# A change to a kernel

A Trainium2 kernel in Tile. Each change is traced through the code before it is run; then its result is given, and at the end why.

## The inputs

From the reference program:

~~~python
D_MODEL = 2048
BATCH = 1
SEQ = 256
DEPTH = 2
N_META = 16
ATTN_HEADS = 16
ATTN_HEAD_DIM = 64
ATTN_WIDTH = ATTN_HEADS * ATTN_HEAD_DIM
Q_BLOCK = 128
CONV_WIDTH = D_MODEL - ATTN_WIDTH
CONV_K = 3
PROJ_WIDTH = 3 * ATTN_WIDTH + ATTN_HEADS + 3 * CONV_WIDTH
S5_GROUP = 16
S5_GROUPS = D_MODEL // S5_GROUP
S5_STATE = 64
S5_MIN_DECAY = 1e-4
S5_DT_MIN = 1e-3
S5_DT_MAX = 1e-1
FFN_HIDDEN = int(math.ceil(8 * D_MODEL / 3 / 256) * 256)
NORM_EPS = 1e-6
N_EVEN = (DEPTH + 1) // 2
N_ODD = DEPTH // 2
kernel_name = "fox_shortconv_s5_hybrid_trunk"
_drawn_inputs = setup_inputs
def setup_inputs(seed: int = 0) -> dict:
    key = jax.random.key(seed)
    ks = jax.random.split(key, 24)
    f32 = jnp.float32
    D = D_MODEL
    def nrm(k, shape, scale):
        return jax.random.normal(k, shape, f32) * scale
    x = nrm(ks[0], (BATCH, SEQ, D), 1.0)
    meta_tokens = nrm(ks[1], (N_META, D), 1.0)
    norm_g = 1.0 + nrm(ks[2], (DEPTH, 4, D), 0.02)
    ab_w_in = nrm(ks[3], (N_EVEN, D, PROJ_WIDTH), D ** -0.5)
    ab_b_f = 3.0 + nrm(ks[4], (N_EVEN, ATTN_HEADS), 0.5)
    ab_conv_w = nrm(ks[5], (N_EVEN, CONV_K, CONV_WIDTH), CONV_K ** -0.5)
    ab_conv_b = nrm(ks[6], (N_EVEN, CONV_WIDTH), 0.02)
    ab_w_o = nrm(ks[7], (N_EVEN, D, D), D ** -0.5)
    s5_a_re = -0.5 + nrm(ks[8], (N_ODD, S5_GROUPS, S5_STATE), 0.01)
    s5_a_im = (jnp.pi * jnp.arange(S5_STATE, dtype=f32))[None, None, :] + nrm(ks[9], (N_ODD, S5_GROUPS, S5_STATE), 0.01)
    s5_log_step = jax.random.uniform(ks[10], (N_ODD, S5_GROUPS), f32, math.log(S5_DT_MIN), math.log(S5_DT_MAX))
    s5_b_re = nrm(ks[11], (N_ODD, S5_GROUPS, S5_STATE, S5_GROUP), (2 * S5_GROUP) ** -0.5)
    s5_b_im = nrm(ks[12], (N_ODD, S5_GROUPS, S5_STATE, S5_GROUP), (2 * S5_GROUP) ** -0.5)
    s5_c_re = nrm(ks[13], (N_ODD, S5_GROUPS, S5_GROUP, S5_STATE), (2 * S5_STATE) ** -0.5)
    s5_c_im = nrm(ks[14], (N_ODD, S5_GROUPS, S5_GROUP, S5_STATE), (2 * S5_STATE) ** -0.5)
    s5_d = nrm(ks[15], (N_ODD, D), 1.0)
    s5_w_glu1 = nrm(ks[16], (N_ODD, D, D), D ** -0.5)
    s5_w_glu2 = nrm(ks[17], (N_ODD, D, D), D ** -0.5)
    ffn_w_gate = nrm(ks[18], (DEPTH, D, FFN_HIDDEN), D ** -0.5)
    ffn_w_up = nrm(ks[19], (DEPTH, D, FFN_HIDDEN), D ** -0.5)
    ffn_w_down = nrm(ks[20], (DEPTH, FFN_HIDDEN, D), FFN_HIDDEN ** -0.5)
    return {"x": x, "meta_tokens": meta_tokens, "norm_g": norm_g,
            "ab_w_in": ab_w_in, "ab_b_f": ab_b_f, "ab_conv_w": ab_conv_w, "ab_conv_b": ab_conv_b, "ab_w_o": ab_w_o,
            "s5_a_re": s5_a_re, "s5_a_im": s5_a_im, "s5_log_step": s5_log_step,
            "s5_b_re": s5_b_re, "s5_b_im": s5_b_im, "s5_c_re": s5_c_re, "s5_c_im": s5_c_im,
            "s5_d": s5_d, "s5_w_glu1": s5_w_glu1, "s5_w_glu2": s5_w_glu2,
            "ffn_w_gate": ffn_w_gate, "ffn_w_up": ffn_w_up, "ffn_w_down": ffn_w_down}
def setup_inputs(seed=0):
    import zlib
    import numpy as np
    out = dict(_drawn_inputs(seed))
    spreads = {}
    factors = {'ab_conv_b': 3.06,
     's5_a_re': 200.0,
     's5_a_im': 38.712,
     's5_log_step': 41.824,
     's5_b_re': 53.968,
     's5_b_im': 53.928,
     's5_c_re': 53.544,
     's5_c_im': 53.76}
    for name, (base, spread) in spreads.items():
        noise = np.random.default_rng([zlib.crc32(name.encode()), seed]).standard_normal(out[name].shape)
        drawn = base * np.exp(spread * noise) if base else spread * noise
        out[name] = __import__('jax').numpy.asarray(drawn.astype(out[name].dtype))
    for name, factor in factors.items():
        out[name] = (out[name] * factor).astype(out[name].dtype)
    return out
~~~

## The kernel

This version passes the check below. Parts that the changes do not touch are left out, as marked.

~~~python
import math
from collections import deque
from contextlib import ExitStack
import concourse.bass as bass
import concourse.tile as tile
from concourse import mybir
from concourse.masks import make_identity
from concourse._compat import with_exitstack
F32 = mybir.dt.float32
F32R = mybir.dt.float32r
BF16 = mybir.dt.bfloat16
I32 = mybir.dt.int32
# ... lines 13 to 15 left out
PSUM = bass.MemoryType.PSUM
DRAM = bass.MemoryType.DRAM
P = 128
D = 2048
KT = D // P
NMETA = 16
NREAL = 256
NT = NMETA + NREAL
HEADS = 16
# ... lines 25 to 31 left out
PAIRS = 64
# ... lines 33 to 55 left out
class Weights:
    def __init__(self, nc, raws, parts):
        self.nc, self.raws, self.parts = nc, raws, parts
        self.plan = []
        self.raw, self.split = {}, {}
        self.nd = self.nh = self.nl = self.at = 0
        self.ahead = SA
    def add(self, src, shape):
        self.plan.append((src, shape))
# ... lines 65 to 76 left out
        t = self.raws.tile([P, CHUNK], F32, tag="raw", name=f"raw{i}")
# ... lines 78 to 83 left out
        self.raw[i] = t
# ... lines 85 to 89 left out
    def _lo(self, i):
        n = math.prod(self.plan[i][1])
        raw, hi = self.raw.pop(i), self.split[i][0]
        lo = self.parts.tile([P, CHUNK], F32R, tag="wlo", name=f"wlo{i}")
        self.nc.vector.tensor_tensor(lo[:, :n], raw[:, :n], hi[:, :n].bitcast(F32), op=ALU.subtract)
# ... lines 95 to 125 left out
):
    nc = tc.nc
    const = ctx.enter_context(tc.tile_pool(name="const", bufs=1))
    keep = ctx.enter_context(tc.tile_pool(name="keep", bufs=1))
    raws = ctx.enter_context(tc.tile_pool(name="raws", bufs=RB))
    parts = ctx.enter_context(tc.tile_pool(name="parts", bufs=WB))
    tmp = ctx.enter_context(tc.tile_pool(name="tmp", bufs=2))
    tiny = ctx.enter_context(tc.tile_pool(name="tiny", bufs=1))
    dram = ctx.enter_context(tc.tile_pool(name="dram", bufs=1, space=DRAM))
    ctx.enter_context(tc.manual_schedule())
    W = Weights(nc, raws, parts)
    def rows(w):
        return w.rearrange("(k p) c -> p k c", p=P)
    w_in = rows(ab_w_in[0])
    def three(base, j, k0):
        v = w_in[:, k0:k0 + 2, base:base + 3 * WIDTH].rearrange("p k (g c) -> p k g c", g=3)
        return v[:, :, :, j * P:(j + 1) * P]
    QKV, BCX = 0, 3 * WIDTH + HEADS
    for c in range(8):
        W.add(three(QKV, 0, 2 * c), (2, 3, P))
    W.add(w_in[:, :, 3 * WIDTH:BCX], (KT, HEADS))
    def tiles3(base, j):
        for g in range(3):
            c0 = base + g * WIDTH + j * P
            for k0 in (0, 8):
                W.add(w_in[:, k0:k0 + 8, c0:c0 + P], (8, P))
    IN_BLOCKS = [b for j in range(6) for b in ((BCX, j), (QKV, j + 1))] + [(QKV, 7), (BCX, 6), (BCX, 7)]
    for base, j in IN_BLOCKS:
        tiles3(base, j)
    def plan_cols(w, kts, c0, n, step=2):
        for k0 in range(kts[0], kts[1], step):
            k1 = min(k0 + step, kts[1])
            W.add(rows(w)[:, k0:k1, c0:c0 + n], (k1 - k0, n))
    for b in range(4):
        plan_cols(ab_w_o[0], (0, KT), b * 512, 512)
    def hidden_blocks(t0, t1):
        return [(a, min(a + 3, t1)) for a in range(t0, t1, 3)]
    def plan_ffn(l):
        for t0, t1 in THIRDS:
            for a, b in hidden_blocks(t0, t1):
                for k0 in range(0, KT, 2):
                    for w in (ffn_w_gate[l], ffn_w_up[l]):
                        W.add(rows(w)[:, k0:k0 + 2, a * P:b * P], (2, (b - a) * P))
            for o in range(4):
                plan_cols(ffn_w_down[l], (t0, t1), o * 512, 512)
    plan_ffn(0)
    GLU_ORDER = [(c, i) for c in range(6) for i in range(2)] + [(6, 0), (7, 0), (6, 1), (7, 1)]
    for a, b in GLU_BLOCKS:
        for c, i in GLU_ORDER:
            W.add(rows((s5_w_glu2, s5_w_glu1)[i][0])[:, 2 * c:2 * c + 2, a * P:b * P], (2, (b - a) * P))
    plan_ffn(1)
    ident = const.tile([P, P], F32, name="ident")
    make_identity(nc, ident)
    mean_w = const.tile([P, P], F32, name="mean_w")
    nc.vector.memset(mean_w, 1.0 / D)
    ones_w = const.tile([P, P], F32, name="ones_w")
    nc.vector.memset(ones_w, 1.0)
    ew = tiny.tile([P, 2], F32, name="ew")
    eps_t, warm_t = ew[:, 0:1], ew[:, 1:2]
    nc.vector.memset(eps_t, EPS)
    hT = keep.tile([P, KT, NT], F32, name="hT")
    xh = keep.tile([P, KT, NT], F32R, name="xh")
    xl = keep.tile([P, KT, NT], F32R, name="xl")
    m = keep.tile([P, KT, NT], F32, name="m")
    m_flat = m.rearrange("p k c -> p (k c)")
    mn = m_flat[:, :2 * D].rearrange("p (a d) -> p a d", a=2)
    act_scope = ExitStack()
    actp = act_scope.enter_context(tc.tile_pool(name="actp", bufs=1))
    ah = actp.tile([P, KT, NT], F32R, name="ah")
    al = actp.tile([P, KT, NT], F32R, name="al")
    a_scope = ExitStack()
    ap1 = a_scope.enter_context(tc.tile_pool(name="ap1", bufs=1))
    ap2 = a_scope.enter_context(tc.tile_pool(name="ap2", bufs=2))
    load_scope = ExitStack()
    ld = load_scope.enter_context(tc.tile_pool(name="ld", bufs=1))
    gn = ld.tile([P, P], F32, name="gn")
    cn = ld.tile([64, P], F32, name="cn")
    nc.scalar.dma_start(out=gn, in_=norm_g.rearrange("i j (k p) -> (i j k) p", p=P))
    def load_x(c0, c1):
        nc.sync.dma_start(out=mn[:, :, c0:c1], in_=x[0].rearrange("(a p) d -> p a d", p=P)[:, :, c0:c1])
    mt = ld.tile([NMETA, D], F32, name="mt")
    nc.sync.dma_start(out=mt, in_=meta_tokens)
    load_x(0, 128)
    nc.scalar.dma_start(out=cn[0:24, :], in_=ab_conv_w[0].rearrange("j (k p) -> (j k) p", p=P))
    nc.scalar.dma_start(out=cn[24:32, :], in_=ab_conv_b[0].rearrange("(k p) -> k p", p=P))
# ... lines 211 to 220 stand in the diff
    load_x(128, 512)
    W.dma(2)
    load_x(512, 1024)
    W.dma(3)
    load_x(1024, 1536)
    W.dma(4)
    load_x(1536, 2048)
    pt = aux()
    nc.tensor.transpose(pt[:, :P], gn, ident)
    nc.vector.tensor_copy(gT, pt[:, :P])
    pt = aux()
    nc.tensor.transpose(pt[:, :32], cn[:32, :], ident[:32, :32])
    nc.vector.tensor_copy(cT, pt[:, :32])
    def gcol(i, j, k):
        c = (i * 4 + j) * KT + k
        return gT[:, c:c + 1]
    def mm3(ps, hi, lo, bh, bl, first, last):
        nc.tensor.matmul(ps, hi, bh, start=first, stop=False)
        nc.tensor.matmul(ps, hi, bl, start=False, stop=False)
        nc.tensor.matmul(ps, lo, bh, start=False, stop=last)
    class Squares:
        def __init__(self, n, direct=2, cols=NT):
            self.n, self.i, self.direct, self.cols = n, 0, direct, cols
            self.acc, self.rest = None, []
        def add(self, src, eng=None):
            eng = eng or nc.gpsimd
            sq = tmp.tile([P, NT], F32, tag="sq", name="sq", bufs=6)
            nc.scalar.activation(sq[:, :self.cols], src, AF.Square)
            if self.i == 0:
                self.acc = tmp.tile([P, NT], F32, tag="sqacc", name="sqacc")
                eng.tensor_copy(self.acc[:, :self.cols], sq[:, :self.cols])
            elif self.i < self.n - self.direct:
                eng.tensor_tensor(self.acc[:, :self.cols], self.acc[:, :self.cols], sq[:, :self.cols], op=ALU.add)
            else:
                self.rest.append(sq)
            self.i += 1
        def root(self, ps):
            parts_ = self.rest[:1] + [self.acc] + self.rest[1:] if self.direct > 1 else [self.acc] + self.rest
            blocks = token_blocks(self.cols)
            nb = len(blocks)
            for i, t in enumerate(parts_):
                for b, (b0, b1, _) in enumerate(blocks):
                    nc.tensor.matmul(ps[:, b:b + 1], t[:, b0:b1], mean_w[:, :1], start=(i == 0 and b == 0),
                                     stop=(i == len(parts_) - 1), skip_group_check=True)
            v = self.v = tmp.tile([P, 4], F32, tag="rv", name="rv")
            nc.scalar.activation(v[:, :nb], ps[:, :nb], AF.Sqrt, bias=eps_t)
            nc.vector.reciprocal(v[:, :nb], v[:, :nb])
        def spread(self, po):
            for b, (b0, b1, k0) in enumerate(token_blocks(self.cols)):
                nc.tensor.matmul(po[:, b0 + k0:b1], self.v[:, b:b + 1].to_broadcast([P, P]), ident[:, k0:], start=True, stop=True)
            return po
        def rsqrt(self, new_bank, tag, in_psum=False):
            self.root(new_bank())
            po = self.spread(new_bank())
            if in_psum:
                return po
            r = tmp.tile([P, NT], F32, tag=tag, name=tag)
            nc.scalar.copy(r[:, :self.cols], po[:, :self.cols])
            return r
    def token_blocks(cols):
        return [(0, 128, 0), (128, 256, 0), (144, 272, 112)][:3 if cols == NT else 2]
    def block(outs, chunks, kt_of, x_h, x_l, total, done, tick):
        seen = 0
        for _ in range(chunks):
            hi, lo = W.next()
            nk = hi.shape[1]
            for o, ps in enumerate(outs):
                for k in range(nk):
                    kt = seen + k
                    cs = slice(o * P, (o + 1) * P)
                    mm3(ps, hi[:, k, cs], lo[:, k, cs], x_h[:, kt_of + kt], x_l[:, kt_of + kt], kt == 0, kt == total - 1)
                if seen + nk == total:
                    done(o)
            seen += nk
            tick()
    def block3(done):
        for o in range(3):
            ps = bank()[:, :NT]
            for k0 in (0, 8):
                hi, lo = W.next()
                for k in range(8):
                    mm3(ps, hi[:, k], lo[:, k], xh[:, k0 + k], xl[:, k0 + k], k0 + k == 0, k0 + k == KT - 1)
                if k0:
                    done(o, ps)
                tick()
    queues = [deque() for _ in range(3)]
    def tick():
        for q in queues:
            if q:
                for f in q.popleft():
                    f()
    def drain():
        while any(queues):
            tick()
    def warm(func):
# ... lines 316 to 322 stand in the diff
        nc.vector.tensor_copy(hT[:, k], pt[:, :NT])
        nc.scalar.activation(xh[:, k], hT[:, k], AF.Identity, scale=gcol(0, 0, k))
        ins.add(hT[:, k])
    def load_lo(k):
        nc.vector.scalar_tensor_tensor(xl[:, k], hT[:, k], gcol(0, 0, k), xh[:, k].bitcast(F32), op0=ALU.mult, op1=ALU.subtract)
    oh = ap1.tile([96, HEADS], BF16, name="oh")
    ident_b = const.tile([P, P], BF16, name="ident_b")
    mask_b = const.tile([P, P], BF16, name="mask_b")
    ones_r = ap1.tile([HEADS, NT], F32, name="ones_r")
    nc.vector.tensor_copy(ident_b, ident)
    nc.gpsimd.memset(mask_b, 0.0)
    nc.gpsimd.affine_select(out=mask_b, in_=mask_b, pattern=[[-1, P]], compare_op=ALU.is_ge, fill=NEG, base=0, channel_multiplier=1)
    nc.gpsimd.memset(ones_r, 1.0)
# ... lines 336 to 350 stand in the diff
        z = ap2.tile([HEADS, NT], F32, tag="fz", name="fz", bufs=1)
        a = ap2.tile([HEADS, NT], F32, tag="fa", name="fa", bufs=1)
        def f1():
            nc.vector.tensor_tensor(z, ps[:HEADS, :NT], r_in["r"][:HEADS], op=ALU.mult)
            nc.vector.tensor_scalar_add(z, z, bf_t)
            nc.vector.scalar_tensor_tensor(a, z, -1.0, z, op0=ALU.mult, op1=ALU.max)
            nc.scalar.activation(a, a, AF.Tanh, scale=0.5)
        def f2():
            nc.vector.tensor_scalar(a, a, 0.5, 0.5, op0=ALU.mult, op1=ALU.add)
            nc.scalar.activation(a, a, AF.Ln)
            warm(AF.Exp)
        def f3():
            nc.vector.scalar_tensor_tensor(z, z, 0.0, a, op0=ALU.min, op1=ALU.add)
# ... lines 364 to 374 stand in the diff
        st = {}
        pv = aux()
        for b, (b0, b1) in enumerate(QB):
            nc.tensor.transpose(pv[:b1 - b0, b * P:(b + 1) * P], v[:, b0:b1], ident)
        vn = ap2.tile([P, 2, P], F32, tag="vn", name="vn", bufs=1)
        for b, (b0, b1) in enumerate(QB):
# ... lines 381 to 407 stand in the diff
        for b, (b0, b1) in enumerate(QB):
            n = b1 - b0
            s = st["p"][b]
# ... lines 411 to 417 stand in the diff
                    nc.scalar.activation(pt[:n, h], sv[:, h], AF.Exp, bias=mx[:n, h:h + 1], accum_out=sm[:n, h:h + 1])
            else:
                n = 64
                pt = p2z
                nc.vector.tensor_reduce(mx[:n, :1], s[:n, :NT], axis=AX.X, op=ALU.max, negate=True)
                nc.scalar.activation(pt[:n], s[:n, :NT], AF.Exp, bias=mx[:n, :1], accum_out=sm[:n, :1])
            st["e"].append((n, pt, sm))
    def attn_norm(st, bs):
        for b in bs:
            n, pt, sm = st["e"][b]
            k = 2 if b < 2 else 1
            nc.vector.reciprocal(sm[:n, :k], sm[:n, :k])
            for h in range(k):
                v = pt[:n, h] if b < 2 else pt[:n]
                nc.vector.tensor_scalar_mul(v, v, sm[:n, h:h + 1])
    def attn_2(j, st):
        p0, p1 = st["e"][0][1], st["e"][1][1]
        px = aux()
        for b, (b0, b1) in enumerate(QB):
            nc.tensor.transpose(px[:b1 - b0, b * P:(b + 1) * P], p2z[:, b0:b1], ident)
        nc.scalar.copy(ptz[j % 2][:32], px[:32, 256:320])
        st["pt"] = []
        for h in range(2):
            f = slice(32 * h, 32 * h + 32)
            ps = aux()
            nc.tensor.transpose(ps[:, 0:128], p0[:, h], ident)
            nc.tensor.transpose(ps[:, 128:240], p1[:112, h, 0:128], ident[:112, :112])
            nc.tensor.transpose(ps[:112, 256:368], p1[:112, h, 128:240], ident[:112, :112])
            t = ap2.tile([P, 416], F32, tag="pt", name="pt")
            nc.scalar.copy(t[:, 0:240], ps[:, 0:240])
            nc.vector.tensor_copy(t[:, 240:272], px[:, f])
            nc.scalar.copy(t[:112, 272:384], ps[:112, 256:368])
            nc.vector.tensor_copy(t[:112, 384:416], px[:112, 128 + 32 * h:160 + 32 * h])
            st["pt"].append(t)
# ... lines 452 to 476 stand in the diff
    def bcx_done(j):
        st = {}
        def f(o, ps):
            r = r_in["r"]
            t = ap2.tile([P, NT], F32, tag="bcx"[o], name="bcx"[o], bufs=1 if o else 2)
            nc.vector.tensor_tensor(t, ps, r, op=ALU.mult)
            st[o] = t
            if o < 2:
                return
            z = ap2.tile([P, NT], F32, tag="z", name="z", bufs=1)
            acc = ap2.tile([P, NT], F32, tag="cv", name="cv", bufs=1)
            w = [cT[:, i * 8 + j:i * 8 + j + 1] for i in range(3)]
            nc.gpsimd.tensor_tensor(z, st[1], st[2], op=ALU.mult)
            jj = 8 + j
            def taps():
                nc.vector.scalar_tensor_tensor(acc[:, 1:], z[:, :NT - 1], w[1], acc[:, 1:], op0=ALU.mult, op1=ALU.add)
                nc.vector.scalar_tensor_tensor(acc[:, 2:], z[:, :NT - 2], w[0], acc[:, 2:], op0=ALU.mult, op1=ALU.add)
                nc.gpsimd.tensor_tensor(acc, acc, st[0], op=ALU.mult)
            queues[1].extend([
                [lambda: nc.scalar.activation(acc, z, AF.Identity, scale=w[2], bias=cT[:, 24 + j:25 + j])],
                [taps],
                [lambda: nc.scalar.copy(ah[:, jj], acc)],
# ... lines 499 to 508 stand in the diff
    for k in range(KT):
        if k == 0:
            load_kt(0)
            W.ahead = 1
            cur = W.next()
            W.ahead = SA
            load_kt(1)
            load_lo(0)
            load_kt(2)
            load_lo(1)
        elif k % 2 == 0:
            cur = W.next()
        if k + 3 < KT:
            load_kt(k + 3)
        if k + 2 < KT:
            load_lo(k + 2)
        for o in range(3):
            mm3(qkv_ps[o][:, :NT], cur[0][:, k % 2, o], cur[1][:, k % 2, o], xh[:, k], xl[:, k], k == 0, k == KT - 1)
    fg_hi, fg_lo = W.next()
    for k in range(KT):
        mm3(fg_ps[:HEADS, :NT], fg_hi[:, k], fg_lo[:, k], xh[:, k], xl[:, k], k == 0, k == KT - 1)
    ins.root(aux())
    load_scope.close()
    def qkv_first():
        r = r_in["r"] = tmp.tile([P, NT], F32, tag="r", name="r")
        nc.scalar.copy(r, ins.spread(aux())[:, :NT])
        warm(AF.Tanh)
        f = qkv_done(0, s0)
        for o in range(3):
            f(o, qkv_ps[o][:, :NT])
    s0 = st
    queues[0].extend([[qkv_first]] + fg_steps(fg_ps))
    def attend(j, s):
        queues[0].extend([
            [], [lambda: s.update(attn_1(j, s["q"], s["k"], s["v"]))], [lambda: attn_exp(s)], [lambda: attn_norm(s, (0,))],
            [lambda: attn_norm(s, (1, 2))], [lambda: attn_2(j, s)], [], [lambda: attn_3(j, s)]])
    attend(0, st)
    for base, j in IN_BLOCKS:
        if base == BCX:
            block3(bcx_done(j))
        else:
            st = {}
            block3(qkv_done(j, st))
            attend(j, st)
    pool = {}
    def open_m():
        sc = ExitStack()
        pool["m"] = sc.enter_context(tc.tile_pool(name="mp", bufs=1))
# ... lines 557 to 565 stand in the diff
                mt = m[:, 4 * b + o, :cols]
                if first and last and b == 3:
                    sqs.add(pss[o])
                    nc.vector.tensor_copy(mt, pss[o])
                    return
                if first:
                    nc.scalar.copy(mt, pss[o])
                else:
                    nc.vector.tensor_tensor(mt, mt, pss[o], op=ALU.add)
                if last:
# ... lines 576 to 582 stand in the diff
    m_scope = open_m()
    ps2_scope = ExitStack()
    psm = ps2_scope.enter_context(tc.tile_pool(name="psm2", bufs=8, space=PSUM))
    class Sandwich:
        def __init__(self, m, l, i, sqs, nxt, cols):
            self.m = m
            self.l, self.i, self.nxt, self.cols, self.at = l, i, nxt, cols, 0
            self.rs = sqs.rsqrt(bank, "rs", True)
            self.nsq = Squares(KT, direct=1, cols=cols)
        def step(self):
            cols, k = self.cols, self.at
            self.at += 1
            if k < KT:
                t = mt_([P, NT], "hn", 2)
                h = hT[:, k, NT - cols:]
                nc.vector.scalar_tensor_tensor(t[:, :cols], self.m[:, k, :cols], gcol(self.l, self.i, k), self.rs[:, :cols], op0=ALU.mult, op1=ALU.mult)
                (nc.gpsimd if k > 1 else nc.vector).tensor_tensor(h, h, t[:, :cols], op=ALU.add)
            if 0 <= k - 1 < KT:
                h = hT[:, k - 1, NT - cols:]
                nc.scalar.activation(xh[:, k - 1, :cols], h, AF.Identity, scale=gcol(*self.nxt, k - 1))
                self.nsq.add(h)
            for j in range(KT):
                if k == j + (1 if j < 2 else 2):
                    h = hT[:, j, NT - cols:]
                    nc.vector.scalar_tensor_tensor(xl[:, j, :cols], h, gcol(*self.nxt, j), xh[:, j, :cols].bitcast(F32), op0=ALU.mult, op1=ALU.subtract)
        def upto(self, n):
            while self.at < min(n, KT) + 2:
                self.step()
    def ffn(m, sw, cols, down=None):
        r = {}
        osq = Squares(KT, cols=cols)
        def scales():
            r["r"] = sw.nsq.rsqrt(bank, "r")
            warm(AF.Tanh)
            r["h"] = mt_([P, NT], "rh")
            nc.vector.tensor_scalar_mul(r["h"][:, :cols], r["r"][:, :cols], 0.5)
        for ti, (t0, t1) in enumerate(THIRDS):
            for a, b in hidden_blocks(t0, t1):
                n = b - a
                gps = [bank()[:, :cols] for _ in range(n)]
                ups = [bank()[:, :cols] for _ in range(n)]
                gs = mt_([P, 3, NT], "gs")
                us = mt_([P, 3, NT], "us")
                th = mt_([P, 3, NT], "th")
                for c in range(8):
                    for pss in (gps, ups):
                        sw.upto(2 * c + (UA if pss is gps else UB))
                        hi, lo = W.next()
                        if c == 7 and pss is gps and not r:
                            scales()
                        if c == 0:
                            for k in range(2):
                                for w, xx in ((hi, xh), (lo, xh), (hi, xl)):
                                    for o in range(n):
                                        nc.tensor.matmul(pss[o], w[:, k, o * P:(o + 1) * P], xx[:, k, :cols], start=(k == 0 and w is hi and xx is xh), stop=False)
                            tick()
                            continue
                        for o in range(n):
                            for k in range(2):
                                kt = 2 * c + k
                                mm3(pss[o], hi[:, k, o * P:(o + 1) * P], lo[:, k, o * P:(o + 1) * P],
                                    xh[:, kt, :cols], xl[:, kt, :cols], False, kt == KT - 1)
                            if c == 7 and pss is gps:
                                nc.vector.tensor_tensor(gs[:, o, :cols], pss[o], r["r"][:, :cols], op=ALU.mult)
                            elif c == 7:
                                nc.vector.tensor_tensor(us[:, o, :cols], pss[o], r["h"][:, :cols], op=ALU.mult)
                        if c == 7 and pss is gps:
                            nc.scalar.activation(th[:, :n, :cols], gs[:, :n, :cols], AF.Tanh, scale=0.5)
                        tick()
                ghv, uv, tv = gs[:, :n, :cols], us[:, :n, :cols], th[:, :n, :cols]
                dh, dl = ah[:, a - t0:b - t0, :cols], al[:, a - t0:b - t0, :cols]
                queues[2].extend([
                    [lambda ghv=ghv, tv=tv: nc.vector.scalar_tensor_tensor(ghv, tv, 1.0, ghv, op0=ALU.add, op1=ALU.mult)],
                    [lambda ghv=ghv, uv=uv: nc.vector.tensor_tensor(uv, uv, ghv, op=ALU.mult)], [lambda dh=dh, uv=uv: nc.scalar.copy(dh, uv)],
                    [lambda dh=dh, dl=dl, uv=uv: nc.vector.tensor_tensor(dl, uv, dh.bitcast(F32), op=ALU.subtract)]])
            if down:
                down(ti, t1 - t0)
            else:
                project(m, osq, t1 - t0, ah[:, :, :cols], al[:, :, :cols], 0, ti == 0, ti == 2, cols)
        return osq
    par_scope = ExitStack()
    pr = par_scope.enter_context(tc.tile_pool(name="pr", bufs=1))
# ... lines 665 to 669 left out
    sv = {n: pr.tile([P, PAIRS], F32, name=f"s_{n}") for n in sm_names}
    sv.update({n: const.tile([P, PAIRS], F32, name=f"s_{n}") for n in ("lbr", "lbi", "nlbi", "mag4")})
# ... lines 672 to 679 left out
    gk = sv["t0"].rearrange("p (q h) -> p q h", q=4)
# ... lines 681 to 687 left out
    def stt(o, a, sc, b, o0, o1):
        V.scalar_tensor_tensor(o, a, sc, b, op0=o0, op1=o1)
    M_, A_, S_ = ALU.mult, ALU.add, ALU.subtract
# ... lines 691 to 693 left out
    s = sv
# ... lines 695 to 714 left out
    def par_t():
        tt(s["dn"], s["dn"], s["gd"], M_)
        V.tensor_copy(s["an"][:, 2].rearrange("q (g p) -> q g p", g=2), s["ls"].unsqueeze(2).to_broadcast([PAIRS, 2, NST]))
        pt = bank()
        nc.tensor.transpose(pt[:32, 192:256], s["dn"], ident[:64, :64])
        V.tensor_copy(dT, pt[:32, 192:256])
        for i in range(3):
            nc.tensor.transpose(pt[:, i * 64:(i + 1) * 64], s["an"][:, i], ident[:64, :64])
        ts(s["lre"], pt[:, 0:64], -1e-4, 0.0, ALU.min, A_)
        V.tensor_copy(s["lim"], pt[:, 64:128])
        V.tensor_copy(s["dl"], pt[:, 128:192])
# ... lines 726 to 757 left out
    def e_angles():
        for n, tag in (("ph", "cw"), ("t", "bw"), ("n", "xb")):
            ev[n] = pr.tile([P, PAIRS, NE], F32, tag=tag, name=f"e_{n}")
        tt(ev["ph"], s["t3"].unsqueeze(2).to_broadcast([P, PAIRS, NE]), cidx.unsqueeze(1).to_broadcast([P, PAIRS, NE]), M_)
# ... lines 762 to 777 left out
    big.append(len(setup))
# ... lines 779 to 797 left out
    def cmul(o, v, ar, ai, t):
        arb = ar.unsqueeze(2).to_broadcast([P, 4, 16])
        aib = ai.unsqueeze(2).to_broadcast([P, 4, 16])
# ... lines 801 to 813 left out
    def par_tile(k):
        q = slice(4 * k, 4 * k + 4)
        d = loaded.setdefault(k, {})
        def load():
            for i, src in enumerate((s5_b_re, s5_b_im)):
# ... lines 819 to 825 left out
            for i, src in enumerate((s5_c_re, s5_c_im)):
                for g in range(2):
                    nc.sync.dma_start(out=d["cn"][:, i, g], in_=src[0, 8 * k:8 * k + 8].rearrange("g h p -> (g h) p"))
        def b_first():
            d["dd"] = pr.tile([32, 4, 32], F32, name="dd")
            G.tensor_tensor(d["dd"], ident[:32, :32].unsqueeze(1).to_broadcast([32, 4, 32]), dT[:, q].unsqueeze(2).to_broadcast([32, 4, 32]), op=M_)
            G.tensor_tensor(bx, bx, gk.unsqueeze(1).to_broadcast([P, 2, 4, 16]), op=M_)
            cmul([bc[:, i, :, T - 1] for i in range(2)], [bx[:, i] for i in range(2)], s["cre"][:, q], s["cim"][:, q], ct)
        def c_t():
            pt = d["pt"] = bank()
            for i in range(2):
                nc.tensor.transpose(pt[:, i * P:(i + 1) * P], d["cn"][:, i].rearrange("p g n -> p (g n)"), ident)
        def c_e():
            for i in range(2):
                for g in range(2):
                    r = slice(64 * g, 64 * g + 64)
                    v = d["pt"][r, i * P:(i + 1) * P].rearrange("p (q g h) -> p q g h", g=2, h=16)[:, :, g]
# ... lines 843 to 847 left out
        def b_wide(g):
            r, h = slice(64 * g, 64 * g + 64), slice(16 * g, 16 * g + 16)
            G.tensor_copy(wide["b"].rearrange("p i q n h -> p (i q n) h")[r, :, h], bc.rearrange("p i q n h -> p (i q n) h")[r])
        def c_wide(g):
            r, h = slice(64 * g, 64 * g + 64), slice(16 * g, 16 * g + 16)
            G.tensor_copy(wide["c"].rearrange("p i q n h -> p (i q) n h")[r, :, :, h], cc.rearrange("p i q n h -> p (i q) n h")[r, :, 1:])
        def xw(i):
            if not i:
                d["xw"] = pr.tile([P, 2, 512], F32, tag="xb", name="xw")
            pt = d["px"] = bank()
            for j in range(4):
                nc.tensor.transpose(pt[:, j * P:(j + 1) * P], wide["b"][:, i, j].rearrange("p s h -> p (s h)"), ident)
# ... lines 860 to 863 left out
        def kmat():
            pt = d["pk"] = bank()
            for j in range(4):
                for i in range(2):
                    nc.tensor.matmul(pt[:32, j * 64:(j + 1) * 64], wide["b"][:, i, j, T - 1], cc[:, i, j, :T].rearrange("p n h -> p (n h)"), start=(i == 0), stop=(i == 1))
        def k_first():
# ... lines 870 to 872 left out
            tt(o, v.unsqueeze(2).to_broadcast(sh), evn[:32].unsqueeze(1).unsqueeze(3).to_broadcast(sh), M_)
# ... lines 874 to 879 left out
        def etab(i):
# ... lines 881 to 887 left out
            lo = [es[:, x, :, :EB].unsqueeze(2).to_broadcast(sh) for x in range(2)]
            hi = [es[:, x, :, EB:].unsqueeze(3).to_broadcast(sh) for x in range(2)]
# ... lines 890 to 911 left out
    for i in range(0, big[0], 4):
        par.append(setup[i:min(i + 4, big[0])])
    for i in range(*big):
        par.append(setup[i:i + 1])
    for i in range(big[1], len(setup), 4):
        par.append(setup[i:i + 4])
    queues[1].extend(par)
    project(m, osq, KT, ah, al, 0, True, True, NT, range(1, 4))
    queues[1].extend([[]] * BL)
    queues[1].append([open_wide])
# ... lines 922 to 924 left out
    osq = ffn(m, Sandwich(m, 0, 1, osq, (0, 2), NT), NT)
    drain()
    osq.root(bank())
# ... lines 928 to 931 left out
    sg = ctx.enter_context(tc.tile_pool(name="sg", bufs=2))
    sp_scope = ExitStack()
    sp = sp_scope.enter_context(tc.tile_pool(name="sp", bufs=2))
    sps_scope = ExitStack()
    sps = sps_scope.enter_context(tc.tile_pool(name="sps", bufs=1, space=PSUM))
    spx_scope = ExitStack()
    spx = spx_scope.enter_context(tc.tile_pool(name="spx", bufs=3, space=PSUM))
# ... lines 939 to 954 left out
    def f_u(k):
        d = td[k]
        d["U"] = m_flat[:, 4 * NT * (k // 4):4 * NT * (k // 4 + 1)].rearrange("p (q k c) -> p q k c", q=4, k=4)[:, :, k % 4]
        tt(d["U"], d["U"], r_u.unsqueeze(1).to_broadcast([P, 4, NC]), M_)
# ... lines 959 to 965 left out
    def rot(d, src):
        c = d["w1"][:, :NT].unsqueeze(1).to_broadcast([P, 2, NT])
        n = d["w1"][:, NT:].unsqueeze(1).to_broadcast([P, 2, NT])
# ... lines 969 to 981 left out
    def f_scan(k):
# ... lines 983 to 990 left out
        lo, hi = slice(CM - 1, NC - 1), slice(CM, NC)
        G.tensor_tensor(xp[:, 0, :, hi], av[:, 0, :, lo], bv[:, 1, :, lo], op=S_)
        G.tensor_tensor(xp[:, 1, :, hi], av[:, 1, :, lo], bv[:, 0, :, lo], op=A_)
    def f_y(k):
        d = td[k]
        ps = sps.tile([P, 512], F32, tag="y", name="y")
        for j in range(4):
            o = ps[:NC - CM, j * P:(j + 1) * P]
# ... lines 999 to 1004 left out
        nc.scalar.copy(d["yn"].rearrange("c t q h -> c q t h"), ps[:NC - CM].rearrange("c (q t h) -> c q t h", q=4, t=T))
    def f_yt(k):
        d = td[k]
        pt = sps.tile([P, 512], F32, tag="yt", name="yt")
        n = NC - CM
        for t in range(T):
            nc.tensor.transpose(pt[:, t * n:(t + 1) * n], d["yn"][:, t].rearrange("c q h -> c (q h)"), ident[:n, :n])
        y = d["y"] = sp.tile([P, NREAL], F32, tag="yy", name="yy")
        nc.scalar.copy(y.rearrange("p (c t) -> p t c", t=T), pt[:, :NREAL].rearrange("p (t c) -> p t c", t=T))
# ... lines 1014 to 1033 left out
    rs = osq.spread(spx.tile([P, 2, 512], F32, tag="x", name="st1")[:, 0])
    sqs = {}
# ... lines 1036 to 1050 left out
    for k in range(KT + 2):
# ... lines 1052 to 1055 left out
        if 0 <= k - 1 < KT:
            sqs[k - 1] = tmp.tile([P, NT], F32, tag="sq", name="sq", bufs=6)
            nc.scalar.activation(sqs[k - 1], hT[:, k - 1], AF.Square)
# ... lines 1059 to 1063 left out
        if k - 2 in sqs:
            nc.tensor.matmul(xt[:, 0, :NT], mean_w, sqs.pop(k - 2), start=(k == 2), stop=(k == KT + 1))
        if k == KT + 1:
            r_u = tmp.tile([P, NT], F32, tag="r", name="r_u")[:, :NC]
            for t in range(T):
                p = slice(32 * t, 32 * t + 32)
# ... lines 1070 to 1090 left out
    psm = psg_scope.enter_context(tc.tile_pool(name="psg", bufs=6, space=PSUM))
    ps2_scope = ExitStack()
    mr = m[:, :, :NREAL]
    osq = Squares(KT, cols=NREAL)
    ths = {}
    for a, b in GLU_BLOCKS:
        n = b - a
        p2 = [bank()[:, :NREAL] for _ in range(n)]
        p1 = [bank()[:, :NREAL] for _ in range(n)]
# ... lines 1100 to 1102 left out
        def gate(o, a=a, p1=p1):
            tt(mr[:, a + o], p1[o], ths[a][:, o], M_)
            osq.add(mr[:, a + o])
# ... lines 1106 to 1125 left out
        if a == 0:
# ... lines 1127 to 1130 left out
            psm = ps2_scope.enter_context(tc.tile_pool(name="psm3", bufs=8, space=PSUM))
    act_scope = ExitStack()
    actp = act_scope.enter_context(tc.tile_pool(name="actp2", bufs=1))
    ah = actp.tile([P, 15, NREAL], F32R, name="ah2")
    al = actp.tile([P, 15, NREAL], F32R, name="al2")
# ... lines 1136 to 1140 left out
    def h_back(half, kq):
        pt = bank()
        for i in range(4):
            c0 = NMETA + half * P
            nc.tensor.transpose(pt[:, i * P:(i + 1) * P], hT[:, kq * 4 + i, c0:c0 + P], ident)
        queues[0].append([lambda: nc.scalar.copy(hn[:, half, kq * 512:(kq + 1) * 512], pt)])
    def last_down(ti, kts):
# ... lines 1148 to 1150 left out
        for cb in range(4):
            cs = slice(cb * 512, (cb + 1) * 512)
            pss = [bank() for _ in range(2)]
# ... lines 1154 to 1160 left out
            while seen < kts:
                group = [W.next() for _ in range(4 if end and seen + 8 >= kts else 1)]
                sizes = [hi.shape[1] for hi, _ in group]
                seen += sum(sizes)
                for a in range(2):
                    ts_ = slice(a * P, (a + 1) * P)
                    kt = seen - sum(sizes)
                    for (hi, lo), nk in zip(group, sizes):
                        for k in range(nk):
                            nc.tensor.matmul(pss[a], ah[:, kt, ts_], hi[:, k], start=(kt == 0), stop=False)
                            nc.tensor.matmul(pss[a], ah[:, kt, ts_], lo[:, k], start=False, stop=False)
                            nc.tensor.matmul(pss[a], al[:, kt, ts_], hi[:, k], start=False, stop=(kt == kts - 1))
                            kt += 1
                    if seen < kts:
                        continue
                    t = mn[:, a, cs]
                    if ti == 0:
                        nc.scalar.copy(t, pss[a])
                    elif end:
                        finish(a, t, pss[a])
                    else:
                        tt(t, t, pss[a], A_)
                        if ti == 2:
                            nc.scalar.activation(pss[a], t, AF.Square, accum_out=ss[:, a, cb:cb + 1])
                            tt(t, t, gb[:, cs], M_, G)
                tick()
    def finish(a, t, ps):
        r = rs[:, a:a + 1]
        for i in range(2):
            c = slice(256 * i, 256 * (i + 1))
            tt(t[:, c], t[:, c], ps[:, c], A_)
# ... lines 1192 to 1197 left out
        for cb in (1, 0, 2, 3):
            cs = slice(cb * 512, (cb + 1) * 512)
# ... lines 1200 to 1204 left out
        for cb in (0, 2, 1, 3):
            cs = slice(cb * 512, (cb + 1) * 512)
            nc.sync.dma_start(out=out[0, a * P:(a + 1) * P, cs], in_=mn[:, a, cs])
    ffn(mr, Sandwich(mr, 1, 1, osq, (1, 2), NREAL), NREAL, last_down)
# ... lines 1209 to 1215 left out
def kernel(**inputs):
# ... lines 1217 to 1223 left out
    for name in _INS:
        a = _np.ascontiguousarray(inputs[name])
        arrays[f"in_{name}_dram"] = a
        args.append(nc.dram_tensor(f"in_{name}_dram", a.shape, _mybir.dt.from_np(a.dtype), kind="ExternalInput").ap())
    for i, (shape, dtype) in enumerate(_OUTS):
        dt = _mybir.dt.from_np(_np.dtype(dtype))
        args.append(nc.dram_tensor(f"out_{i}_dram", shape, dt, kind="ExternalOutput").ap())
# ... lines 1231 to 1235 left out
~~~

## The check

Each version is built for the chip and then run in the instruction-level simulator with its race detector on. The run must end, and the outputs must be finite and agree with the reference within bounds. A version can fail by a data race, a semaphore race, a deadlock, NaN or inf, wrong values, a read of memory that it has not written, or a refusal by the build. The simulator fills memory that was never written with NaN and refuses most reads of bytes that still belong to an earlier tile. Tile gives a tile its slot at its first write; tiles of one tag take their slots in the order in which the code first writes them, while other ready work may be reordered; a deadlock over slots is found when the kernel is built.

## Change 1, to the kernel above

~~~diff
--- before.py
+++ after.py
@@ -211,10 +211,15 @@
     bf_t = tiny.tile([HEADS, 1], F32, name="bf_t")
     nc.scalar.dma_start(out=bf_t, in_=ab_b_f[0].rearrange("(h o) -> h o", o=1))
     ps_scope = ExitStack()
-    psm = ps_scope.enter_context(tc.tile_pool(name="psm", bufs=4, space=PSUM))
-    psa = ps_scope.enter_context(tc.tile_pool(name="psa", bufs=4, space=PSUM))
+    psm = ps_scope.enter_context(tc.tile_pool(name="psm", bufs=3, space=PSUM))
+    psa = ps_scope.enter_context(tc.tile_pool(name="psa", bufs=3, space=PSUM))
+    pss_ = ps_scope.enter_context(tc.tile_pool(name="pss", bufs=1, space=PSUM))
     def aux():
         return psa.tile([P, 512], F32, tag="aux", name="aux")
+    def bank():
+        return psm.tile([P, 512], F32, tag="mm", name="mm")
+    def heads():
+        return pss_.tile([P, 2, 512], F32, tag="sc", name="sc")
     gT = const.tile([P, P], F32, name="gT")
     cT = const.tile([P, 32], F32, name="cT")
     W.dma(1)
@@ -316,7 +321,7 @@
         nc.scalar.activation(warm_t, eps_t, func)
     ins = Squares(KT, direct=1)
     def load_kt(k):
-        pt = aux()
+        pt = bank() if k % 4 > 1 else aux()
         f = slice(k * P, k * P + P)
         for t0, n, src in ((0, NMETA, mt[:, f]), (NMETA, P, mn[:, 0, f]), (NMETA + P, P, mn[:, 1, f])):
             nc.tensor.transpose(pt[:, t0:t0 + n], src, ident[:n, :n])
@@ -336,15 +341,12 @@
     nc.gpsimd.memset(oh, 0.0)
     for i in range(3):
         nc.vector.tensor_copy(oh[32 * i:32 * i + HEADS], ident_b[32 * i:32 * i + HEADS, 32 * i:32 * i + HEADS])
-    cpos = ap1.tile([96, NT], BF16, name="cpos")
     cneg = ap1.tile([96, NT], BF16, name="cneg")
-    nc.gpsimd.memset(cpos, 0.0)
     nc.gpsimd.memset(cneg, 0.0)
-    qz = [[ap1.tile([P, n], F32, name=f"qz{a}{h}") for h, n in enumerate((240, 240, 64))] for a in range(2)]
     vz = [ap1.tile([P, P], F32, name=f"vz{a}") for a in range(2)]
     p2z = ap1.tile([P, NT], F32, name="p2z")
     ptz = [ap1.tile([P, 64], F32, name=f"ptz{a}") for a in range(2)]
-    for t in [t for q in qz for t in q] + vz + [p2z] + ptz:
+    for t in vz + [p2z] + ptz:
         nc.gpsimd.memset(t, 0.0)
     r_in = {}
     def fg_steps(ps):
@@ -364,11 +366,10 @@
             nc.vector.tensor_tensor_scan(a, ones_r, z, 0.0, op0=ALU.mult, op1=ALU.add)
         def f4(i):
             s = slice(32 * i, 32 * i + HEADS)
-            nc.vector.tensor_copy(cpos[s], a)
+            nc.vector.tensor_scalar_mul(cneg[s], a, -1.0)
             if i < 2:
-                nc.vector.tensor_copy(z, cpos[s])
-                nc.vector.tensor_tensor(a, a, z, op=ALU.subtract)
-            nc.vector.tensor_scalar_mul(cneg[s], cpos[s], -1.0)
+                nc.vector.tensor_copy(z, cneg[s])
+                nc.vector.tensor_tensor(a, a, z, op=ALU.add)
         return [[f1], [f2], [f3], [lambda: f4(0)], [lambda: f4(1)], [lambda: f4(2)]]
     QB = [(0, 128), (128, 240), (240, 272)]
     def attn_1(j, q, k, v):
@@ -381,27 +382,22 @@
             dst = vn[:b1 - b0, b, :] if b < 2 else vz[j % 2][:32]
             nc.scalar.copy(dst, pv[:b1 - b0, b * P:(b + 1) * P])
         st["vn"] = vn
-        st["p"] = []
+        sc = heads()
+        st["p"] = [sc[:, :, 0:128], sc[:, :, 128:368], aux()]
         for b, (b0, b1) in enumerate(QB):
             n = b1 - b0
-            s = aux()
-            if b == 2:
-                nc.tensor.matmul(s[:64, :b1], q[2], k[:, :b1], start=True, stop=False, skip_group_check=True)
+            o, od = [], []
+            for h in range(2):
+                t = st["p"][b][:n, h] if b < 2 else st["p"][b][32 * h:32 * h + 32]
+                o.append(t[:, :b1])
+                od.append(t[:, b0:b1])
+            for h in range(2):
+                f = slice(64 * h, 64 * h + 64)
+                nc.tensor.matmul(o[h], q[f, b0:b1], k[f, :b1], start=True, stop=False, skip_group_check=True)
             for h in range(2):
                 hd = 2 * j + h
-                if b < 2:
-                    o = s[:n, h * 256:h * 256 + b1]
-                    od = s[:n, h * 256 + b0:h * 256 + b1]
-                else:
-                    o = s[32 * h:32 * h + 32, :b1]
-                    od = s[32 * h:32 * h + 32, b0:b1]
-                if b < 2:
-                    nc.tensor.matmul(o, q[h][:, b0:b1], k[:, :b1], start=True, stop=False)
-                g = b == 2
-                nc.tensor.matmul(o, oh[:, hd:hd + 1].to_broadcast([96, n]), cneg[:, :b1], start=False, stop=False, skip_group_check=g)
-                nc.tensor.matmul(o, cpos[:, b0:b1], oh[:, hd:hd + 1].to_broadcast([96, b1]), start=False, stop=False, skip_group_check=g)
-                nc.tensor.matmul(od, ident_b[:n, :n], mask_b[:n, :n], start=False, stop=True, skip_group_check=g)
-            st["p"].append(s)
+                nc.tensor.matmul(o[h], oh[:, hd:hd + 1].to_broadcast([96, n]), cneg[:, :b1], start=False, stop=False, skip_group_check=True)
+                nc.tensor.matmul(od[h], ident_b[:n, :n], mask_b[:n, :n], start=False, stop=True, skip_group_check=True)
         return st
     def attn_exp(st):
         st["e"] = []
@@ -411,7 +407,7 @@
             sm = ap2.tile([P, 2], F32, tag=f"sm{b}", name=f"sm{b}")
             mx = ap2.tile([P, 2], F32, tag=f"mx{b}", name=f"mx{b}")
             if b < 2:
-                sv = s[:n].rearrange("p (h k) -> p h k", h=2)[:, :, :b1]
+                sv = s[:n]
                 pt = ap2.tile([P, 2, b1], F32, tag=f"p{b}", name=f"p{b}", bufs=1)
                 nc.vector.tensor_reduce(mx[:n], sv, axis=AX.X, op=ALU.max, negate=True)
                 for h in range(2):
@@ -452,25 +448,25 @@
     def attn_3(j, st):
         ps = aux()
         vn = st["vn"]
-        for h in range(2):
-            f = slice(64 * h, 64 * h + 64)
-            t = st["pt"][h]
-            nc.tensor.matmul(ps[f, 0:272], vn[:, 0, f], t[:, 0:272], start=True, stop=False)
-            nc.tensor.matmul(ps[f, 128:272], vn[:112, 1, f], t[:112, 272:416], start=False, stop=False)
-            nc.tensor.matmul(ps[f, 240:272], vz[j % 2][:, f], ptz[j % 2][:, 32 * h:32 * h + 32], start=False, stop=True)
+        for b in range(3):
+            for h in range(2):
+                f = slice(64 * h, 64 * h + 64)
+                t = st["pt"][h]
+                if b == 0:
+                    nc.tensor.matmul(ps[f, 0:272], vn[:, 0, f], t[:, 0:272], start=True, stop=False)
+                elif b == 1:
+                    nc.tensor.matmul(ps[f, 128:272], vn[:112, 1, f], t[:112, 272:416], start=False, stop=False)
+                else:
+                    nc.tensor.matmul(ps[f, 240:272], vz[j % 2][:, f], ptz[j % 2][:, 32 * h:32 * h + 32], start=False, stop=True)
         nc.scalar.copy(ah[:, j], ps[:, :NT])
         queues[0].append([lambda: nc.vector.tensor_tensor(al[:, j], ps[:, :NT], ah[:, j].bitcast(F32), op=ALU.subtract)])
     def qkv_done(j, st):
         def f(o, ps):
             r = r_in["r"]
+            t = ap2.tile([P, NT], F32, tag="qkv"[o], name="qkv"[o])
             if o == 0:
-                t = qz[j % 2]
-                for h in range(2):
-                    f = slice(64 * h, 64 * h + 64)
-                    nc.vector.scalar_tensor_tensor(t[h][f], ps[f, :240], 0.125, r[f, :240], op0=ALU.mult, op1=ALU.mult)
-                    nc.vector.scalar_tensor_tensor(t[2][f, 32 * h:32 * h + 32], ps[f, 240:], 0.125, r[f, 240:], op0=ALU.mult, op1=ALU.mult)
+                nc.vector.scalar_tensor_tensor(t, ps, 0.125, r, op0=ALU.mult, op1=ALU.mult)
             else:
-                t = ap2.tile([P, NT], F32, tag="qkv"[o], name="qkv"[o])
                 nc.vector.tensor_tensor(t, ps, r, op=ALU.mult)
             st["qkv"[o]] = t
         return f
@@ -499,10 +495,9 @@
                 [lambda: nc.vector.tensor_tensor(al[:, jj], acc, ah[:, jj].bitcast(F32), op=ALU.subtract)],
             ])
         return f
-    def bank():
-        return psm.tile([P, 512], F32, tag="mm", name="mm")
     fg_ps = aux()
-    qkv_ps = [bank() for _ in range(3)]
+    sc = heads()
+    qkv_ps = [sc[:, 0], sc[:, 1], bank()]
     st = {}
     cur = None
     warm(AF.Sqrt)
@@ -557,9 +552,9 @@
         return sc
     def mt_(shape, tag, bufs=1):
         return pool["m"].tile(shape, F32, tag=tag, name=tag, bufs=bufs)
-    def project(m, sqs, kts, x_h, x_l, kt0, first, last, cols, blocks=range(4)):
+    def project(m, sqs, kts, x_h, x_l, kt0, first, last, cols, blocks=range(4), extra=()):
         for b in blocks:
-            pss = [bank()[:, :cols] for _ in range(4)]
+            pss = [(aux() if b < len(extra) and o == 3 else bank())[:, :cols] for o in range(4)]
             if last and b == 3:
                 warm(AF.Sqrt)
             def done(o, b=b, pss=pss):
@@ -576,7 +571,7 @@
                     sqs.add(mt)
             block(pss, (kts + 1) // 2, kt0, x_h, x_l, kts, done, tick)
     osq = Squares(KT)
-    project(m, osq, KT, ah, al, 0, True, True, NT, (0,))
+    project(m, osq, KT, ah, al, 0, True, True, NT, (0,), (0,))
     drain()
     a_scope.close()
     ps_scope.close()
~~~

### Trace

1. The diff, in order.
- PSUM pools: `psm` 4→3, `psa` 4→3, new `pss_` with one `[P, 2, 512]` tile; `bank` moved up, `heads` added.
- `load_kt`: the transpose tile comes from `bank()` when `k % 4 > 1`.
- Setup: `cpos` and `qz` removed with their memsets.
- `f4`: the three bf16 pieces go straight into `cneg`.
- `attn_1`: scores go into `heads()` plus one `aux()`; q and k are sliced to 64 rows; the `cpos` matmul is gone.
- `attn_exp`: `sv = s[:n]`.
- `attn_3`: loops exchanged.
- `qkv_done`: q becomes a tile of tag "q".
- `qkv_ps`: two halves of `heads()` and one `bank()`.
- `project`: new `extra`; its first call takes an `aux()` for `o == 3`.

2. PSUM space. `[P, 2, 512]` in fp32 is 4096 bytes per partition, two 2 KiB banks. 3 + 3 + 2 = 8 banks, exactly the PSUM. The `sc[:, h]` halves each start on a bank. `psm2` opens after `ps_scope.close()`.

3. SBUF. Removed: `cpos` 544 bytes and `qz` 2·(240+240+64)·4 = 4352. Added: tag "q", 2·1088 = 2176. The total falls.

4. Can the load loop run out of "mm" slots? First writes go `load_kt(2)`, `load_kt(3)` (at k=0, `k + 3`), then `qkv_ps[2]` at the first `mm3`: three slots. `load_kt(6)` takes the slot freed by the copies of tile 2, which need nothing from later PE work. In "aux", 0, 1, 4, 5, 8, 9, 12, 13 rotate, and `fg_ps` is first written after them all. At the end `qkv_ps[2]` holds one mm slot and 14 and 15 use the rest. No cycle.

5. Is the single "sc" slot a deadlock? The first tile holds q and k for pair 0; `qkv_first` is the first entry of `queues[0]` and reads both halves. `attn_1(0)` is entry 8 (counting from 0), later. For pair j, `attn_exp(j)` is the next entry after `attn_1(j)`, and `attn_1(j+1)` comes later still. Every releasing read is issued before the next tile's first write.

6. Aux with three slots. `attn_1` holds `pv` and the b=2 tile. `attn_2` holds `px` and two `ps`, three in all, and each `ps` is released by ACT and DVE copies into `t` (tag "pt", two buffers, two tiles per pair). `attn_3` takes one. In `project`, `b < len(extra)` is 0 < 1 only for the first call, so one aux is held there. By then: blocks tick 6 times, `attend(7)` is appended after tick 78 behind `attend(6)`, and `attn_3(7)` falls on tick 88 of 90, its `al` entry soon after. Even an overlap would leave two slots, and `px` plus one `ps` at a time suffices. The later call has `extra=()`, so the closed pool is not touched.

7. Does tag "q" with two buffers wait on later reads? q(j+2) is first written at its block's `done(0)`. q(2) comes after tick 19, while `attn_1(0)` ran on tick 9. q(7) comes after tick 73; `attend(5)` was appended at tick 60 and `attn_1(5)` is long past. Steady state is nine entries per twelve ticks, so no backlog builds.

8. Removing `cpos`. That matmul added c[query], the same for all keys of one row. Softmax per row does not change by it, and `mx` is now taken from the same shifted scores. The key term and `mask_b` remain.

9. `f4` numerically. First trip: `cneg[0:16] = bf16(-a)`, `z` = that, `a = a + z` is the remainder. Middle trip: the same at 32:48. Last: 64:80 with no update. The old order rounded a and negated; rounding is symmetric, so the pieces match. Rows between are covered by `memset(cneg, 0.0)`, which Tile orders first.

10. Shapes in `attn_1`. b=0: `sc[:, :, 0:128][:128, h]`, `[:, :128]`. b=1: 112 rows, 240 columns, diagonal `128:240`, 112×112 mask. b=2: aux rows 32h to 32h+32, 272 columns, diagonal `240:272`. Head columns reach 368 of 512. `attn_exp` sees `[n, 2, b1]`, matching `mx[:n]` `[n, 2]`; for b=2 all 64 rows by 272 columns are written. lhsT and rhs both start at partition 64h, and their 64 rows hold exactly head h, so the zeros of `qz` are not needed.

11. Written bits. The Trainium skill's PSUM page says a first matmul clears bits over its whole bank × the quadrants written, never data. b=1's start in bank h clears b=0's bits, but that group is complete and its data stays. Heads lie in different banks for b<2. For b=2, h=0 clears quadrant 0 and h=1 only quadrant 1, so the following `start=False` matmuls still add.

12. Row tiles. The two q·k matmuls of a block use rows 0–63 and 64–127 and may overlap. For b<2 they write different banks. For b=2 they share one bank, in quadrants 0 and 1. Is that a collision? The PSUM page records the error for different row tiles in one bank × quadrant, and quotes AWS that different column tiles may use one bank on disjoint partitions; it also quotes that different row tiles may not. Here both differ, and the measured unit, bank × quadrant, is disjoint. The next matmul, K=96, shares rows with both. This stays the least certain access.

13. `attn_3`. With b outermost, h=0 and h=1 groups are open together in one bank, on partitions 0–63 and 64–127: quadrants {0,1} and {2,3}. K is 128 or 112, one row tile. The PSUM page calls groups in different quadrants of one bank independent. These matmuls carry no `skip_group_check`; whether the group check objects is not shown, though a region-wise check sees disjoint quadrants.

14. `qkv_done`: one PSUM input, a scalar and `r` from SBUF, legal on VectorE. `qkv_ps[o][:, :NT]` fits each half. Printed lines keep no use of `cpos` or `qz`.

15. Weighing: no slot cycle, no unwritten read, and the arithmetic is equivalent. The riskiest new access is the b=2 pair of row tiles in one aux bank, closed by the separate quadrants; next is the interleaving in `attn_3`, closed the same way. The forecast is a pass.

Verdict before the run: it passes the check (chance of passing: 77 in 100).

### Result

The version passed the check. It also gave the right result on a Trainium2 chip.

## Why change 1 passed

A near version deadlocked:

~~~text
DeadlockException: Deadlock detected!
Tile mm_607 (needed by I-614, InstMatmult from kernel.py::241) is waiting for a slot of tag 'mm' (without tag= or offset=, a tile's tag is its name) of pool 'psm' (bufs=3); all of that tag's slots are held by mm_176, mm_177, mm_178.
Tile raw15_655 (needed by I-656, InstDMACopy from kernel.py::83) is waiting for a slot of tag 'raw' of pool 'raws' (bufs=4); all of that tag's slots are held by raw11_487, raw12_520, raw13_544, raw14_612.
If the tiles on a line above must be live at the same time, raise bufs= for their tag or give some of them another tag.
  line 1228, in kernel: with _tile.TileContext(nc) as tc:
~~~

From that version to this one:

~~~diff
--- before.py
+++ after.py
@@ -217,4 +217,6 @@
     def aux():
         return psa.tile([P, 512], F32, tag="aux", name="aux")
+    def bank():
+        return psm.tile([P, 512], F32, tag="mm", name="mm")
     def heads():
         return pss_.tile([P, 2, 512], F32, tag="sc", name="sc")
@@ -319,9 +321,6 @@
         nc.scalar.activation(warm_t, eps_t, func)
     ins = Squares(KT, direct=1)
-    lt = {}
     def load_kt(k):
-        if k % 4 == 2:
-            lt[k] = heads()
-        pt = lt[k - k % 2][:, k % 2] if k % 4 > 1 else aux()
+        pt = bank() if k % 4 > 1 else aux()
         f = slice(k * P, k * P + P)
         for t0, n, src in ((0, NMETA, mt[:, f]), (NMETA, P, mn[:, 0, f]), (NMETA + P, P, mn[:, 1, f])):
@@ -497,8 +496,7 @@
             ])
         return f
-    def bank():
-        return psm.tile([P, 512], F32, tag="mm", name="mm")
     fg_ps = aux()
-    qkv_ps = [bank() for _ in range(3)]
+    sc = heads()
+    qkv_ps = [sc[:, 0], sc[:, 1], bank()]
     st = {}
     cur = None
~~~

The tightest place is the handover from the load loop to `block3`. `block3` takes `ps = bank()[:, :NT]` and writes it with `mm3` before its first `tick()`. Only that tick runs `qkv_first`, whose multiplies release the `qkv_ps` tiles. `qkv_first` also needs `ins.spread(aux())`, a TensorE matmul issued after the first `block3` matmuls.

With `psm` at `bufs=3`, `qkv_ps = [sc[:, 0], sc[:, 1], bank()]` leaves a single "mm" slot held at that point. The other two went last to `load_kt(14)` and `load_kt(15)`, which release them through copies already issued. The first `block3` tile therefore gets a slot.

The near version kept `qkv_ps = [bank() for _ in range(3)]`. Its message says that mm_607, needed by the matmul I-614, waits while mm_176, mm_177 and mm_178 hold every slot. These three are likely the `qkv_ps` tiles, and I-614 the first matmul of the first `block3`. Their release stood behind it. The raw15_655 line is likely only the weight prefetch stalling behind.

Moving `load_kt` from `heads()` to `bank()` goes with this, because the one "sc" slot now holds q and k through the loop. The deciding rule comes from the message and the code: with the engines held to the written order by `tc.manual_schedule()`, a tile's first write cannot wait on a release that needs work issued behind that write on the same engine.

The trace in hindsight. The forecast was right. One detail of step 6 is false: in `attn_2` each `ps` is read, and so released, only by the two `nc.scalar.copy` calls, while the `nc.vector.tensor_copy` calls into `t` read `px`. The slot count of that step is not affected.

Step 4 decided the case only in part. It counted that `qkv_ps[2]` holds one mm slot and closed with "No cycle", but it did not follow the first `block3` tile, which is written before the tick that runs `qkv_first`. Step 5 made that comparison for the "sc" slot only. Step 15 accordingly named the b=2 row tiles as the riskiest access, not this handover.

The run settles step 13's doubt whether the group check objects to the interleaved groups without `skip_group_check`. The correct result on the chip answers step 12's doubt about the two row tiles in one bank for this kernel; it does not prove the general rule.

To carry over. When a PSUM pool loses a buffer under `tc.manual_schedule()`, count the slots still held at the first write of each later tile, and check that at least one slot of the tag is free or is released by reads issued before that write, rather than all of them by reads in a deferred queue that runs after it.
